# A change to a kernel

A Trainium2 kernel in raw Bass. Each change is traced through the code before it is run; then its result is given, and at the end why.

## The inputs

From the reference program:

~~~python
D_MODEL = 1024
BATCH = 1
SEQ = 256
DEPTH = 2
HEAD_DIM = 64
HEADS_PER_GROUP = 8
DILATION_GROUPS = ((128, 1), (512, 4), (2048, 16))
N_GROUPS = len(DILATION_GROUPS)
ATTN_WIDTH = N_GROUPS * HEADS_PER_GROUP * HEAD_DIM
ATTN_OUT_WIDTH = HEADS_PER_GROUP * HEAD_DIM
CONV_CH = D_MODEL
CONV_WIDTH = 31
D_FF = ((8 * D_MODEL // 3 + 255) // 256) * 256
IN_WIDTH = 3 * ATTN_WIDTH + 2 * CONV_CH + 2 * D_MODEL
ROPE_THETA = 10000.0
Q_BLOCK = 128
EPS = 1e-6
NEG = -1e30
MIX_WIDTH = D_MODEL
FOURIER_WIDTH = MIX_WIDTH // 2
N_HEADS = (MIX_WIDTH - FOURIER_WIDTH) // HEAD_DIM
N_KV_HEADS = 2
KV_GROUP = N_HEADS // N_KV_HEADS
WINDOW = 128
BLOCK = 128
D_FF_2 = 2816
CONV_WIDTH_2 = 3
Q_COLS = N_HEADS * HEAD_DIM
KV_COLS = N_KV_HEADS * HEAD_DIM
IN_COLS = FOURIER_WIDTH + Q_COLS + 2 * KV_COLS
_drawn_inputs = setup_inputs
def setup_inputs(seed=0):
    out = dict(first_inputs(seed))
    for name, value in second_inputs(seed + 1).items():
        if name != "x":
            out[name + "_2"] = value
    return out
def setup_inputs(seed=0):
    import zlib
    import numpy as np
    out = dict(_drawn_inputs(seed))
    spreads = {}
    factors = {'ffn1_norm': 3.976,
     'mix_norm': 4.738,
     'q_norm': 8.0,
     'k_norm': 8.0,
     'conv_ln_g': 3.813,
     'conv_ln_b': 3.227,
     'ffn2_norm': 4.735,
     'norm1_2': 3.7,
     'b_fourier_2': 3.787,
     'q_norm_2': 8.0,
     'k_norm_2': 8.0,
     'sink_2': 8.0,
     'g_fourier_out_2': 6.17,
     'g_attn_out_2': 5.374,
     'norm2_2': 5.554,
     'conv_b_2': 5.508}
    for name, (base, spread) in spreads.items():
        noise = np.random.default_rng([zlib.crc32(name.encode()), seed]).standard_normal(out[name].shape)
        drawn = base * np.exp(spread * noise) if base else spread * noise
        out[name] = __import__('jax').numpy.asarray(drawn.astype(out[name].dtype))
    for name, factor in factors.items():
        out[name] = (out[name] * factor).astype(out[name].dtype)
    return out
~~~

## The kernel

This version passes the check below. Parts that the changes do not touch are left out, as marked.

~~~python
import math
import numpy as np
import concourse.bass as bass
from concourse import mybir
F32 = mybir.dt.float32
F32R = mybir.dt.float32r
ALU = mybir.AluOpType
ACT = mybir.ActivationFunctionType
AX = mybir.AxisListType
P = 128
D = 1024
S = 256
KT = D // P
L = 2
DFF = 2816
JT = DFF // P
# ... lines 17 to 20 left out
TAPS = 31
HALF = TAPS // 2
EPS = 1e-6
NEG = -1e30
TAPS_GLU, TAPS_QK, TAPS_V, TAPS_HEAD = 7, 6, 8, 16
SLOTS = 3
# ... lines 27 to 40 left out
FFN2_0 = WOUT0 + 8
# ... lines 42 to 52 left out
P1 = {}
P2 = {}
def _columns(table, spec):
    at = 0
    for name, n in spec:
        table[name] = at
        at += n
    return at
NP1 = _columns(P1, [("ffn1", 8), ("mix", 8), ("ffn2", 8), ("final", 8), ("glu_b", 16), ("qk_b", 24),
                    ("gate_b", 16), ("qk_g", 6), ("conv_w", 8 * TAPS), ("conv_b", 8), ("ln_g", 8),
                    ("ln_b", 8), ("proj_b", 8)])
NP2 = _columns(P2, [("norm1", 8), ("q_g", 1), ("k_g", 1), ("sink", 8), ("four_b", 4), ("four_g", 4),
# ... lines 65 to 71 stand in the diff
GATE_BANKS = (2, 7)
# ... lines 73 to 85 left out
ADDED = tuple(range(QK0, QK0 + 12)) + tuple(range(GATE0, GATE0 + 6))
ADDED_IN = tuple(sum(c % SLOTS == s for c in ADDED) for s in range(SLOTS))
# ... lines 88 to 91 left out
class Count:
# ... lines 93 to 96 left out
    def at(self, name, ahead=0):
        v = self.n.get(name, 0) + ahead
        for reg, per in self.loops:
            if per.get(name, 0):
                v = reg * per[name] + v
        return v
    def up(self, name, k=1):
        self.n[name] = self.n.get(name, 0) + k
        self.followed.add(name)
        return self.at(name)
    def enter(self, reg, per):
        self.loops.append((reg, per))
        before = dict(self.n), self.followed
# ... lines 110 to 112 left out
        before = dict(self.n), self.followed
# ... lines 114 to 118 left out
    def leave(self, before, times):
        _, per = self.loops.pop()
        before, outer = before
# ... lines 122 to 127 left out
_FFN_LOOP = dict(hi=3, lo=3, pe=3, slot=3, load0=16, load1=16, load2=16, half=1, up=2, silu=2, prod=2,
                 hidhi=2, hid=2)
PER_FFN1 = dict(_FFN_LOOP)
# ... lines 131 to 134 left out
def _ffns(n):
    return dict(half=n * (PAIRS - 1), up=n * JT, silu=n * JT, prod=n * JT, hidhi=n * JT, hid=n * JT,
# ... lines 137 to 147 stand in the diff
    o=4, yc=4, asq=4, asum=1, astat=1, astd=1, uhi=2, uh=2, dft=1, ghi=4, g=4, seq=1, fhi=2, f=2, yf=2, fsum=1, fstat=1,
    fstd=1, mf=4, mixhi=4, mixh=4, wo=1, tap0=JT, conv3=JT, link=1 + 2 * 2 + 3 + 1 + 8 + 1 + 2 + 1 + 2 + 1 + 1 + JT)
class Semaphores:
    NAMES = ("const", "prmld", "gains", "xld0", "xld1", "xld2", "xld3", "load0a", "hi0a", "lo0a", "bv", "mask1", "mask2",
             "spread2", "hi", "lo", "pe", "x", "sq", "stat", "std", "h32", "hhi", "h", "prm", "silu", "prod", "hidhi", "hid",
             "half", "sig", "u", "z", "zg", "turn0", "turn1", "turn2", "zsq", "qstat", "qvar", "qstd", "qrstd", "qbc", "bg", "rot",
# ... lines 154 to 160 stand in the diff
    state = {"at": -(-nc.sbuf_base // 64) * 64}
    def sb(name, shape, dt, at=None):
        size = int(np.prod(shape[1:])) * 4
        if at is None:
            at = state["at"]
            state["at"] += -(-size // 64) * 64
        return nc.alloc_sbuf_tensor_at(name, shape, dt, offset=at)
# ... lines 168 to 172 left out
    h_lo = sb("h_lo", [P, KT, S], F32R)
# ... lines 174 to 179 stand in the diff
    prm_all = sb("prm_all", [P, L * (NP1 + NP2)], F32)
    prm = sb("prm", [P, max(NP1, NP2)], F32)
    qk_bg = sb("qk_bg", [P, 4 * QK_CHUNKS], F32)
    gate_hb = sb("gate_hb", [P, 16], F32)
    std = sb("std", [P, 2, S], F32)
    rstd = sb("rstd", [P, 2, S], F32)
    small = sb("small", [P, 96], F32)
    at_a = state["at"]
# ... lines 188 to 190 left out
    at_v = state["at"]
    v_sb = sb("v", [P, 2, GROUPS * 512], F32)
    hid_hi = sb("hid_hi", [P, 2, S], F32R, at_v)
    hid_lo = sb("hid_lo", [P, 2, S], F32R, at_v + 2048)
    silu_t = sb("silu_t", [P, 2, S], F32, at_v + 4096)
# ... lines 196 to 201 stand in the diff
    n_lo = sb("n_lo", [P, KT, S], F32R, at_u + KT * S * 4)
# ... lines 203 to 217 left out
    last_hi = sb("last_hi", [P, 2, S], F32R, at_t)
    last_lo = sb("last_lo", [P, 2, S], F32R, at_t + 2048)
    end_hi = sb("end_hi", [P, 2, S], F32R, at_t + 4096)
    end_lo = sb("end_lo", [P, 2, S], F32R, at_t + 6144)
# ... lines 222 to 228 left out
    epsv = sb("epsv", [P, S], F32, at_a + 14336)
    pt2 = sb("pt2", [P, 2, 4, P], F32, at_a + 16384)
    ya = sb("ya", [P, 4, S], F32, at_a + 20480)
# ... lines 232 to 237 stand in the diff
    c3 = sb("c3", [P, 2, 2, S], F32, at_a + 6144)
    g_hi = sb("g_hi", [P, 2, 2, 512], F32R, at_u)
    g_lo = sb("g_lo", [P, 2, 2, 512], F32R, at_u + 8192)
    yf = sb("yf", [P, 4, S], F32, at_u + 16384)
# ... lines 242 to 244 left out
    psum = nc.alloc_psum_tensor("bank", [P, 8, 512], F32)
    bank = [psum[:, i, :] for i in range(8)]
    ident = const[:, C["ident"]:C["ident"] + P]
# ... lines 248 to 254 stand in the diff
        return t.rearrange("p (j s) -> p j s", j=2)
    def natural(t):
        return t.rearrange("p (i e) -> p e i", e=2)
    def evens_first(t):
        return t.rearrange("p (e i) -> p e i", e=2)
    def sp_program(sp):
        cnt = Count({})
        def chunk(c, src, half):
            sp.wait_ge(sem["lo"], cnt.up("lo"))
            w = CW // 2 if half else CW
            sp.dma_start(raw[:, c % SLOTS, 0:w], src[:, 0:w]).then_inc(load[c % SLOTS], 16)
# ... lines 266 to 322 left out
    def pe_program(pe):
        cnt = Count(dict(lo=SLOTS))
        first = {}
        mm = nc.tensor.matmul
        def mm3(out, w_hi, w_lo, a_hi, a_lo, start=False):
# ... lines 328 to 330 left out
        def take(name, k=1):
            pe.wait_ge(sem[name], cnt.up(name, k))
        def tile(part, c, i, n=P):
            return part[:, c % SLOTS, i * P:i * P + n]
        def gates_and_values(t):
# ... lines 336 to 338 left out
            for k in range(KT):
# ... lines 340 to 347 left out
                for j in range(2):
# ... lines 349 to 355 stand in the diff
                take("lo")
            for k in range(nk):
                if by_halves and k == KT // 2:
                    take("lo")
                if added and k == KT // 2:
# ... lines 361 to 382 stand in the diff
            mm(bank[7][:, 0:S], ones, xsq[:, 0, :], start=True, stop=True).then_inc(sem["stat"], 1)
# ... lines 384 to 386 left out
        def down(c, first=False, of_hi=hid_hi, of_lo=hid_lo):
            take("lo")
            for k in range(2):
                take("hid")
# ... lines 391 to 397 stand in the diff
                for k in range(2):
# ... lines 399 to 413 stand in the diff
                pairs(cb + (4 if early else 3), bank[1], 0, KT, n_hi, n_lo, True)
                if not early:
                    down(cb + 4, first)
            pairs(cb, bank[0], 0, KT, n_hi, n_lo, True, ready="h", by_halves=by_halves)
            pairs(cb + 1, bank[1], 0, KT, n_hi, n_lo, True, stat_after=4 if by_halves else 2 if early else 3)
            cnt.up("sq", 4)
            times = PAIRS - 3 if early else PAIRS - 4
            two_tiles(True)
            with pe.Fori(0, times) as i:
                before = cnt.enter(i, per)
                two_tiles(False)
                cnt.leave(before, times)
            if early:
                c = cb + FFN_CHUNKS - 4
                take("up")
                pairs(c, bank[0], 0, KT, n_hi, n_lo, True)
# ... lines 430 to 436 stand in the diff
                    take("up")
# ... lines 438 to 444 stand in the diff
                take("z")
# ... lines 446 to 453 left out
            for c in spread_at(i):
                if c == 0:
                    take("qrstd")
                if c >= 2:
                    pe.wait_ge(sem["qk"], first["qk"] + c - 1)
# ... lines 459 to 507 left out
        def value_chunk(j, c, a_hi_all, a_lo_all, ready=None):
            g = j // 2
            take("lo")
            for k in range(4):
# ... lines 512 to 514 left out
                for st in range(2):
                    a_hi, a_lo = (t[:, kt, st * P:(st + 1) * P] for t in (a_hi_all, a_lo_all))
# ... lines 517 to 519 left out
        def both_stats():
            take("ssum")
            mm(bank[7][:, 0:S], ones, xsq[:, 0, :], start=True, stop=True)
            for st in range(2):
                last = mm(bank[6][:, st:st + 1], xsq[:, 0, st * P:(st + 1) * P], ones[:, 0:1], start=True, stop=True)
# ... lines 525 to 533 stand in the diff
                if j == 1:
# ... lines 535 to 585 left out
            for p in range(4):
                if p >= 2:
                    pe.wait_ge(sem["mix"], cnt.at("mix", p - 1))
                for e in range(2):
                    pairs(PROJ0 + 4 + 2 * p + e, bank[4 + p % 2], 4 * e, 4, s_hi, s_lo, e == 0,
# ... lines 591 to 597 stand in the diff
                for k in range(k0, k1):
                    if ready and k % 2 == 0:
# ... lines 600 to 628 left out
            last.then_inc(sem["stat"], 1)
# ... lines 630 to 686 left out
        def attention(h, quarter):
# ... lines 688 to 693 left out
            elif quarter == 4:
                values2(h)
# ... lines 696 to 703 stand in the diff
                    take("h")
                last = mm3(bank[0][:, 0:S], tile(hi, B_K, k), tile(lo, B_K, k), n_hi[:, k, :], n_lo[:, k, :], start=(k == 0))
            last.then_inc(sem["pe"], 1)
            def in_q0(quarter):
                if quarter == 2:
                    raw_stats()
# ... lines 710 to 721 stand in the diff
                    last = mm3(bank[0][:, st * P:(st + 1) * P], a_hi, a_lo, tile(hi, B_V, k), tile(lo, B_V, k),
# ... lines 723 to 751 left out
        def dft_part(c, k, st):
            a_hi, a_lo = (t[:, k, st * P:(st + 1) * P] for t in (f_hi, f_lo))
# ... lines 754 to 812 left out
                    mm(bank[4][:, 0:S], ones, ysq[:, 0, :], start=True, stop=True).then_inc(sem["fstat"], 1)
# ... lines 814 to 829 left out
                last.then_inc(sem["wo" if m == 0 else "pe"], 1)
# ... lines 831 to 845 left out
    def act_program(act):
        cnt = Count(dict(pe=SLOTS))
        now = {"x": x, "wide": sq}
        fn = nc.scalar.activation
        def take(name, k=1):
            act.wait_ge(sem[name], cnt.up(name, k))
        def split(c, half=False, added=False):
# ... lines 853 to 857 left out
            if added:
                act.wait_ge(sem["hi"], cnt.at("hi", 1))
                fn(lo[:, s, CW // 2:CW], hi[:, s, CW // 2:CW].bitcast(F32), ACT.Copy, scale=-1.0).then_inc(sem["minus"], 1)
            cnt.up("hi")
# ... lines 862 to 875 stand in the diff
        def scaled_high(p):
            take("h32")
            fn(n_hi[:, 2 * p:2 * p + 2, :], now["wide"][:, 2 * p:2 * p + 2, :], ACT.Copy).then_inc(sem["hhi"], 1)
        def squares(p):
            take("x")
            fn(xsq[:, 2 * p:2 * p + 2, :], now["x"][:, 2 * p:2 * p + 2, :], ACT.Square).then_inc(sem["sq"], 1)
        def projection(c0, half):
            for m in range(KT):
                split(c0 + m + 2, half(c0 + m + 2))
                take("pe")
# ... lines 886 to 895 stand in the diff
            take("up")
# ... lines 897 to 900 left out
        def last_hidden(u):
            take("prod")
            fn(last_hi[:, u, :], prod_t[:, u, :], ACT.Copy).then_inc(sem["hidhi"], 1)
# ... lines 904 to 916 stand in the diff
            with act.Fori(0, PAIRS - 2) as i:
                before = cnt.enter(i, PER_FFN1)
                split(cb + 4)
                silu1(0)
                take("pe")
                split(cb + 5)
                take("half")
                hidden(0)
                take("pe")
                split(cb + 6)
                silu1(1)
                take("pe")
                hidden(1)
                cnt.leave(before, PAIRS - 2)
            c = cb + FFN_CHUNKS - 4
            split(c + 2)
            silu1(0)
            last_hidden(0)
            split(c + 3)
            silu1(1)
            last_hidden(1)
            split(c + 4)
            split(c + 5)
            cnt.up("half")
            cnt.up("pe", 4)
        def qk_step1(i):
            take("pe")
            if i < 2 * QK_CHUNKS:
                src = bank[(QK0 + i) % 3]
                if i >= 3:
                    take("rope")
                for j in range(2):
                    t = qk_tile(i) + j
                    last = fn(zt[:, i % 3, 0, j, :], src[:, j * S:(j + 1) * S], ACT.Identity, scale=col(P1, "qk_g", qk_gain(i)),
                              bias=qk_bg[:, t:t + 1])
# ... lines 952 to 985 left out
        def first_inputs():
            scaled_high(0)
            first_high(0)
            scaled_high(1)
            first_high(1)
            scaled_high(2)
            scaled_high(3)
            act.wait_ge(load[1], 16)
            fn(hi[:, 1, :], raw[:, 1, :], ACT.Copy).then_inc(sem["hi"], 1)
            for p in range(4):
                squares(p)
            take("prm")
        def layer1(l):
            if l == 0:
                first_inputs()
# ... lines 1001 to 1008 stand in the diff
            take("pe")
            split(VA0 + 3)
            take("pe")
            load_sqrt()
# ... lines 1013 to 1018 stand in the diff
                take("h32")
                fn(h_hi[:, 2 * p:2 * p + 2, :], sq[:, 2 * p:2 * p + 2, :], ACT.Copy).then_inc(sem["hhi"], 1)
# ... lines 1021 to 1090 left out
            def mix_high(p):
                take("mix")
                fn(h_hi[:, 2 * p:2 * p + 2, :], sq[:, 2 * p:2 * p + 2, :], ACT.Copy).then_inc(sem["mixhi"], 1)
# ... lines 1094 to 1096 left out
                split(PROJ0 + 9 + 2 * p, True)
# ... lines 1098 to 1104 stand in the diff
                last = fn(c3[:, u, e, :], ub[:, u, e, 0:S], ACT.Identity, scale=at(4 * e), bias=at(4 * e + 3))
# ... lines 1106 to 1121 left out
                def at(u):
                    return lambda q: prm[:, bass.ds(i * 16 + (P2["conv"] + 16 + 8 * u + q), 1)]
# ... lines 1124 to 1160 left out
        def head_inputs(i):
            take("pe")
            nt, at = (1, 0) if i == 0 else (2, 2 * i - 1)
            src = two(bank[i])[:, 0:nt, :]
# ... lines 1165 to 1169 left out
        def exps2(h):
            for i in range(4):
                take("nm")
                at = 4 * h + i
                src = p2[:, h % 2, i // 2, i % 2, 0:S + 1]
                fn(src, src, ACT.Exp, scale=-1.0, bias=nmx[:, at:at + 1], accum_out=den[:, at:at + 1]).then_inc(sem["p"], 1)
# ... lines 1176 to 1180 left out
        def y_out(h):
            act.wait_ge(sem["o"], cnt.at("o", 1))
            fn(ysq[:, h, :], bank[6][:, 0:S], ACT.Square).then_inc(sem["asq"], 1)
            fn(ya[:, h, :], bank[6][:, 0:S], ACT.Copy).then_inc(sem["yc"], 1)
        def dft_high(st, part):
            src = bank[st] if part == 0 else bank[(2, 7)[st]]
            fn(g_hi[:, st, part, :], src[:, :], ACT.Copy, scale=small[:, 94 + st:95 + st]).then_inc(sem["ghi"], 1)
        def mix_high(tiles, src):
# ... lines 1189 to 1207 stand in the diff
            split(B_DFT0)
# ... lines 1209 to 1255 left out
                last.then_inc(sem["yf"], 1)
            split(B_WO0 + 2)
            take("fstat")
            fn(std[:, 1, :], bank[4][:, 0:S], ACT.Sqrt, scale=1.0 / 512, bias=eps).then_inc(sem["fstd"], 1)
# ... lines 1260 to 1274 left out
        act.dma_start(prm[:, 0:KT], d["prm"][:, P1["ffn1"]:P1["ffn1"] + KT]).then_inc(sem["gains"], 16)
        for p in range(4):
            act.dma_start(x[:, 2 * p:2 * p + 2, :], d["x"][:, 2 * p:2 * p + 2, :]).then_inc(sem[f"xld{p}"], 16)
        act.dma_start(prm_all[:, :], d["prm"]).then_inc(sem["prmld"], 16)
        act.dma_start(const[:, :], d["const"][:, 0:C["mask1"]]).then_inc(sem["const"], 16)
# ... lines 1280 to 1283 left out
        for l in range(L):
# ... lines 1285 to 1294 stand in the diff
        now = {"x": x, "wide": sq}
        start = {}
        roped = {}
        def take(name, k=1):
            v.wait_ge(sem[name], cnt.up(name, k))
        def pe_after(c):
            return start["pe"] + (c + 1)
        def link(ins):
            ins.then_inc(sem["link"], 1)
            v.wait_ge(sem["link"], cnt.up("link"))
# ... lines 1305 to 1311 left out
            return v.tensor_tensor(out, full, high.bitcast(F32), ALU.subtract).then_inc(sem[name], 1)
# ... lines 1313 to 1329 stand in the diff
                return prm_all[:, at:at + 1]
            return col(table, gain, t)
        def scale_x(p, table, gain):
            take("x")
            for j in range(2):
                t = 2 * p + j
                last = v.tensor_scalar(now["wide"][:, t, :], now["x"][:, t, :], gain_of(table, gain, t), None, ALU.mult)
            last.then_inc(sem["h32"], 1)
        def scaled_low(p):
            take("hhi")
            low_part(n_lo[:, 2 * p:2 * p + 2, :], now["wide"][:, 2 * p:2 * p + 2, :], n_hi[:, 2 * p:2 * p + 2, :], "h")
# ... lines 1341 to 1344 left out
            v.tensor_tensor(xsq[:, 0, :], xsq[:, 0, :], xsq[:, 1, :], ALU.add).then_inc(sem["ssum"], 1)
# ... lines 1346 to 1348 left out
        def up(u, c, out):
            v.wait_ge(sem["pe"], c)
            v.tensor_tensor(out, two(bank[u][:, :]), rstd[:, 0, :].unsqueeze(1).broadcast_to([P, 2, S]), ALU.mult)\
                .then_inc(sem["up"], 1)
        def product(u, value_of):
            take("silu")
            v.tensor_tensor(prod_t[:, u, :], silu_t[:, u, :], value_of[:, u, 1, :], ALU.mult).then_inc(sem["prod"], 1)
# ... lines 1356 to 1361 left out
        def end_hidden(u):
            take("hidhi")
            low_part(end_lo[:, u, :], prod_t[:, u, :], end_hi[:, u, :], "hid")
# ... lines 1365 to 1370 stand in the diff
                    take("dpair")
                else:
                    v.wait_ge(sem["pe"], pe_after(c))
                add_to_x(2 + p, p, factor)
        def scaled_residual(c, factor, table, gain):
            for p in range(4):
                if p < 3:
                    take("dpair")
                else:
                    v.wait_ge(sem["pe"], pe_after(c))
                add_to_x(2 + p, p, factor)
                scale_x(p, table, gain)
# ... lines 1383 to 1394 stand in the diff
                if m % 2:
                    v.wait_ge(sem["pe"], pe_after(c0 + m))
# ... lines 1397 to 1400 left out
            v.wait_ge(sem["pe"], pe_after(c0 + KT - 1))
            add_to_x(OUT_BANKS[3], 3, factor)
# ... lines 1403 to 1419 stand in the diff
                split(cb + 4)
                up(0, i * 3 + after0, up_t[:, 0, :, :])
                product(0, up_t)
                split(cb + 5)
                hidden(0)
                split(cb + 6)
                up(1, i * 3 + (after0 + 2), up_t[:, 1, :, :])
                product(1, up_t)
                hidden(1)
                cnt.leave(before, PAIRS - 2)
            c = cb + FFN_CHUNKS - 4
            split(c + 2)
            up(0, pe_after(c), up_t[:, 0, :, :])
            product(0, up_t)
            split(c + 3)
            last_hidden(0)
# ... lines 1436 to 1446 stand in the diff
            both = zt[:, i % 3, :, :, :]
# ... lines 1448 to 1451 left out
        def qk_scale(c, late=False):
# ... lines 1453 to 1456 left out
            v.tensor_tensor(t, norm_of, t, ALU.mult).then_inc(sem["qk"], 1)
# ... lines 1458 to 1466 left out
        def conv_taps(u_done):
            for q in range(4):
                v.wait_ge(sem["u"], u_done + (2 * q + 2))
                before = [None, None]
                for k in range(TAPS):
                    for j in range(2):
                        t = 2 * q + j
                        src = upad[:, t, k:k + S]
# ... lines 1475 to 1477 left out
                        else:
                            v.wait_ge(sem["link"], before[j])
                            ins = v.scalar_tensor_tensor(cv[:, t, :], src, w, cv[:, t, :], ALU.mult, ALU.add)
                        if k < TAPS - 1:
                            ins.then_inc(sem["link"], 1)
# ... lines 1483 to 1486 left out
        def add_values(g, c, scale=None):
# ... lines 1488 to 1504 left out
        def first_inputs():
            def arrived(p):
                v.wait_ge(sem[f"xld{p}"], 16)
                v.sem_inc(sem["x"], 1)
                scale_x(p, P1, "ffn1")
            v.wait_ge(sem["gains"], 16)
            arrived(0)
            scaled_low(0)
            arrived(1)
            first_low(0)
            scaled_low(1)
            arrived(2)
            first_low(1)
            scaled_low(2)
            arrived(3)
            scaled_low(3)
            v.wait_ge(sem["hi"], 2)
# ... lines 1522 to 1539 stand in the diff
            take("std")
# ... lines 1541 to 1545 left out
            for p in range(4):
                n32 = sq[:, 2 * p:2 * p + 2, :]
                v.tensor_tensor(n32, n32, rstd[:, 0, :].unsqueeze(1).broadcast_to([P, 2, S]), ALU.mult)\
                    .then_inc(sem["h32"], 1)
# ... lines 1550 to 1651 left out
            for p in range(4):
                v.wait_ge(sem["pe"], pe_after(PROJ0 + 5 + 2 * p))
# ... lines 1654 to 1659 left out
                v.tensor_tensor(sq[:, 2 * p:2 * p + 2, :], t1[:, :, :], t2[:, :, :], ALU.add).then_inc(sem["mix"], 1)
                if p < 3:
                    split(PROJ0 + 8 + 2 * p, True)
                mix_low(p)
# ... lines 1664 to 1672 stand in the diff
                last = v.scalar_tensor_tensor(c3[:, u, e, :], ub[:, u, e, 1:S + 1], at(4 * e + 1), c3[:, u, e, :],
# ... lines 1674 to 1696 left out
                def at(u):
                    return lambda q: prm[:, bass.ds(i * 16 + (P2["conv"] + 16 + 8 * u + q), 1)]
# ... lines 1699 to 1779 left out
        def dft_low(st, part):
            take("ghi")
            src = bank[st] if part == 0 else bank[(2, 7)[st]]
# ... lines 1783 to 1787 left out
        def mix_half(i, src, gain, tiles):
            link(v.reciprocal(rstd[:, i, :], std[:, i, :]))
            for b in range(2):
                for t in (2 * b, 2 * b + 1):
                    last = v.scalar_tensor_tensor(src[:, t, :], src[:, t, :], col(P2, gain, t), rstd[:, i, :], ALU.mult, ALU.mult)
                last.then_inc(sem["mf"], 1)
# ... lines 1794 to 1800 left out
        def layer2(l):
            start["pe"] = cnt.at("pe")
            roped["rope"] = cnt.at("rope")
            v.tensor_copy(prm[:, 0:NP2], prm_all[:, L * NP1 + l * NP2:L * NP1 + (l + 1) * NP2]).then_inc(sem["prm"], 1)
            take("prm")
# ... lines 1806 to 1814 stand in the diff
            head_var(0)
# ... lines 1816 to 1820 left out
            v.wait_ge(sem["pe"], pe_after(B_V))
            for st in range(2):
                last = v.tensor_scalar(v2[:, st, :], bank[0][:, st * P:(st + 1) * P], small[:, 94 + st:95 + st], None, ALU.mult)
# ... lines 1824 to 1829 stand in the diff
            normed2(0, 0)
# ... lines 1831 to 1846 left out
            dft_low(0, 0)
# ... lines 1848 to 1853 stand in the diff
            normed2(3, 1)
# ... lines 1855 to 1862 left out
            v.tensor_tensor(ysq[:, 0, :], ysq[:, 0, :], ysq[:, 3, :], ALU.add).then_inc(sem["asum"], 1)
# ... lines 1864 to 1873 left out
            mix_half(1, yf, "four_g", 0)
            split(B_WO0 + 3, True)
            split(B_WO0 + 4, True)
            take("wo")
            pair_done(0)
            scaled_low(0)
            v.wait_ge(sem["pe"], pe_after(B_WO0 + 2))
            pair_done(1)
            split(B_FFN0)
            scaled_low(1)
            v.wait_ge(sem["pe"], pe_after(B_WO0 + 3))
            pair_done(2)
            v.wait_ge(sem["pe"], pe_after(B_WO0 + 4))
# ... lines 1887 to 1890 left out
            now["layer"] = l + 1
# ... lines 1892 to 1903 stand in the diff
            cnt.end(before, PER_LAYER2)
    def pool_program(pool):
        cnt = Count({})
        for l in range(L):
            layer = cnt.begin()
            for c in ADDED:
                pool.wait_ge(sem["minus"], cnt.up("minus"))
                pool.dma_start(lo[:, c % SLOTS, CW // 2:CW], d["w1"][l * CHUNKS1 + c][:, CW // 2:CW], accum_op=ALU.add)\
                    .then_inc(sem[f"added{c % SLOTS}"], 16)
            cnt.end(layer, dict(minus=len(ADDED)))
    with nc.Block() as block:
        @block.sync
        def _(sp):
# ... lines 1917 to 1921 left out
        def _(pe):
            pe_program(pe)
        @block.scalar
        def _(act):
            act_program(act)
        @block.vector
        def _(v):
            dve_program(v)
        @block.gpsimd
        def _(pool):
# ... lines 1932 to 1937 left out
def _pair_chunks(w, tile_pairs, k0=0, nk=None):
    t = _tiles(w, w.shape[0] // P, w.shape[1] // P)
    nk = nk or t.shape[0]
# ... lines 1941 to 1955 left out
def _constants():
# ... lines 1957 to 1973 left out
    for qt in range(2):
# ... lines 1975 to 1979 left out
        at = C["mask1"] + qt * 2 * S
        c[:, at:at + 2 * S] = np.where(np.concatenate(valid, axis=1), 0, NEG)
# ... lines 1982 to 1988 stand in the diff
    half = np.zeros((HD, ROWS * HD), np.float32)
# ... lines 1990 to 1995 left out
def _layout(i):
    w1, bv, prm = [], [], []
# ... lines 1998 to 2022 left out
        gains = np.concatenate([np.tile(i["q_norm"][l], (1, 2)), np.tile(i["k_norm"][l], (1, 2))]).T
# ... lines 2024 to 2042 left out
        wo = i["w_o_2"][l]
# ... lines 2044 to 2050 left out
        cw, cb = i["conv_w_2"][l], i["conv_b_2"][l]
# ... lines 2052 to 2070 left out
~~~

## The check

Each version is built for the chip and then run in the instruction-level simulator with its race detector on. The run must end, and the outputs must be finite and agree with the reference within bounds. A version can fail by a data race, a semaphore race, a deadlock, NaN or inf, wrong values, a read of memory that it has not written, or a refusal by the build. The simulator fills memory that was never written with NaN and refuses most reads of bytes that still belong to an earlier tile. The race detector takes semaphore waits and drains, with what follows from them, as order. Queue order serves between TensorE's matmuls and transposes, except in the row-tile case below; on another engine it does not order a compute instruction's write after an earlier compute instruction's read, whatever the distance. It also counts as data races, when nothing orders them, two engines on one PSUM bank and 32-partition quadrant, reads included; two matmuls from different row tiles of one tiling mode into one bank and quadrant; and two Pool instructions in which different Q7 cores both read or both write the same 16 partitions, the cores being counted from each operand's start partition. A wait on an engine's compute instruction covers its earlier compute instructions. Most reads of SBUF or PSUM bytes last written under another tensor's name are refused, padding included.

## Change 1, to the kernel above

~~~diff
--- before.py
+++ after.py
@@ -65,7 +65,7 @@
                     ("attn_g", 4), ("norm2", 8), ("conv", JT * 8)])
 C = {}
 NCONST = _columns(C, [("ident", P), ("ones", P), ("heads", P), ("rot", P), ("cos1", S), ("sin1", S),
-                      ("cos2", S), ("sin2", S), ("eps", 1),
+                      ("cos2", S), ("sin2", S), ("eps", 1), ("eps2", 1),
                       ("sums", 2 * HD - 2), ("mask1", 4 * S), ("mask2", 2 * S)])
 V_BANKS = ((0, 1), (2, 3), (0, 1))
 PROJ_BANKS = (0, 2, 3, 7)
@@ -137,11 +137,11 @@
                 dpair=3 * n)
 PER_LAYER1 = dict(
     _stream(CHUNKS1), **_ffns(2), minus=len(ADDED), added0=16 * ADDED_IN[0], added1=16 * ADDED_IN[1],
-    added2=16 * ADDED_IN[2], x=16, sq=16, stat=4, std=4, h32=16, hhi=16, h=16, prm=1,
+    added2=16 * ADDED_IN[2], x=12, sq=12, stat=3, std=3, h32=16, hhi=16, h=16, prm=1,
     bv=32, sig=8, u=8, z=12, qstat=12, qstd=2, qrstd=2, qbc=12, zg=12, turn0=4 * 64, turn1=4 * 64, turn2=4 * 64, rope=12, qk=12, bg=1, v=3, gate=8,
     s=16, nm=16, p=16, rd=8, pn=16, pt=16, ptc=16, o=8, yc=4, ythi=2, yth=2,
     conv=8, mu=1, cc=8, csq=4, cvar=1, cstd=1, cn=4, cs=4, cshi=4, csh=4, mix=4, mixhi=4, mixh=4,
-    ssum=3, link=2 * 3 + 1 + 2 * 2 + KT * (TAPS - 1) + 12 + 2 + 4)
+    ssum=3, link=2 * 3 + 2 * 2 + KT * (TAPS - 1) + 12 + 2 + 4)
 PER_LAYER2 = dict(
     _stream(CHUNKS2), **_ffns(1), x=8, sq=8, ssum=2, stat=2, std=2, h32=8, hhi=8, h=8, prm=1,
     z=3, zsq=3, qstat=2, qvar=2, qstd=2, qrstd=2, rot=3, rope=3, qbc=3, qk=3, v=1, s=4, nm=16, p=16, pn=8, pt=8, ptc=8,
@@ -154,7 +154,7 @@
              "rope", "qk", "v", "gate", "s", "nm", "p", "pt", "ptc", "o", "ythi", "yth", "conv", "mu", "cc", "csq", "cvar",
              "cstd", "cn", "cs", "cshi", "csh", "mix", "mixhi", "mixh", "link", "out", "up", "tap0", "dpair", "conv3",
              "uhi", "uh", "dft", "ghi", "g", "seq", "fhi", "f", "ssum", "rd", "pn", "yc", "asq", "asum", "astat", "astd",
-             "yf", "fsum", "fstat", "fstd", "mf", "wo", "minus", "added0", "added1", "added2")
+             "yf", "fsum", "fstat", "fstd", "mf", "wo", "fgain", "psq", "plink", "psum", "pstat", "pstd", "minus", "added0", "added1", "added2")
 def build(nc, d):
     sem = {n: nc.alloc_semaphore("s_" + n) for n in Semaphores.NAMES}
     load = [nc.alloc_semaphore(f"s_load{i}") for i in range(SLOTS)]
@@ -174,6 +174,7 @@
     sq = sb("sq", [P, KT, S], F32)
     const = sb("const", [P, C["mask1"]], F32)
     eps = const[:, C["eps"]:C["eps"] + 1]
+    eps2 = const[:, C["eps2"]:C["eps2"] + 1]
     at_m = state["at"]
     mask_f = sb("mask_f", [P, 2, 2 * S], F32)
     mask2 = sb("mask2", [P, 2, S], F32, at_m)
@@ -196,6 +197,7 @@
     prod_t = sb("prod_t", [P, 2, S], F32, at_v + 6144)
     up_t = sb("up_t", [P, 2, 2, S], F32, at_v + 8192)
     xsq = sb("xsq", [P, KT, S], F32, at_a + 16384)
+    psq = sb("psq", [P, KT, S], F32, at_a)
     at_u = state["at"]
     upad = sb("upad", [P, KT, UPW], F32)
     n_hi = sb("n_hi", [P, KT, S], F32R, at_u)
@@ -232,6 +234,7 @@
     zz = sb("zz", [P, 5, S], F32, at_v)
     r1 = sb("r1", [P, 2, S], F32, at_v + 5120)
     r2 = sb("r2", [P, 2, S], F32, at_v + 7168)
+    fin = sb("fin", [P, 2, S], F32, at_v + 9216)
     p2 = sb("p2", [P, 2, 2, 2, S + 4], F32, at_t + 2048)
     zsq2 = sb("zsq2", [P, 2, S], F32, at_t)
     ub = sb("ub", [P, 2, 2, S + 2], F32, at_a)
@@ -248,7 +251,7 @@
     ones = const[:, C["ones"]:C["ones"] + P]
     heads = const[:, C["heads"]:C["heads"] + P]
     rot = const[:, C["rot"]:C["rot"] + P]
-    nmx, den, rden, _, nsink = (small[:, 16 * i:16 * i + 16] for i in range(5))
+    nmx, den, rden, fgain, nsink = (small[:, 16 * i:16 * i + 16] for i in range(5))
     def col(table, name, i=0):
         return prm[:, table[name] + i:table[name] + i + 1]
     def two(t):
@@ -349,7 +352,8 @@
                     last = mm3(out[:, j * S:(j + 1) * S], tile(hi, c, 2 * k + j), tile(lo, c, 2 * k + j),
                                h_hi[:, k, :], h_lo[:, k, :], start=(k == 0 and j == 0))
             last.then_inc(sem["pe"], 1)
-        def pairs(c, out, k0, nk, a_hi, a_lo, start, ready=None, stat_after=None, by_halves=False, added=False):
+        def pairs(c, out, k0, nk, a_hi, a_lo, start, ready=None, stat_after=None, by_halves=False, added=False,
+                  final_after=None):
             if by_halves:
                 pe.wait_ge(sem["lo0a"], 1)
             else:
@@ -361,22 +365,17 @@
                     take(f"added{c % SLOTS}", 16)
                 if k == stat_after:
                     summed_stat()
+                if k == final_after:
+                    final_stat(bank[6][:, 0:S], 1)
                 if ready and k % 2 == 0:
                     take(ready)
                 for j in range(2):
                     last = mm3(out[:, j * S:(j + 1) * S], tile(hi, c, 2 * k + j), tile(lo, c, 2 * k + j),
                                a_hi[:, k0 + k, :], a_lo[:, k0 + k, :], start=start and k == 0 and j == 0)
             last.then_inc(sem["pe"], 1)
-        def stat_pair(p, squares):
-            take("sq")
-            for j in range(2):
-                last = mm(bank[7][:, 0:S], ones, squares[:, 2 * p + j, :], start=(p + j == 0),
-                          stop=(p == 3 and j == 1), skip_group_check=True)
-            if p == 3:
-                last.then_inc(sem["stat"], 1)
-        def spare_products(n):
-            for _ in range(n):
-                mm(bank[6][:, 0:S], ones, const[:, C["cos1"]:C["cos1"] + S], start=True, stop=True)
+        def final_stat(out, seam):
+            pe.wait_ge(sem["psum"], seam)
+            mm(out, ones, psq[:, 0, :], start=True, stop=True).then_inc(sem["pstat"], 1)
         def summed_stat():
             take("ssum")
             pe.wait_ge(sem["const"], 16)
@@ -391,7 +390,7 @@
                 for m in range(KT):
                     last = down_tile(c, k, m, of_hi, of_lo, start=first and k == 0 and m % 2 == 0)
                 last.then_inc(sem["half" if k == 0 else "pe"], 1)
-        def last_down(c, norm_follows, of_hi, of_lo):
+        def last_down(c, of_hi, of_lo):
             take("lo")
             take("hid", 2)
             for m in range(KT):
@@ -399,15 +398,10 @@
                     last = down_tile(c, k, m, of_hi, of_lo)
                 if m % 2:
                     last.then_inc(sem["dpair" if m < KT - 1 else "pe"], 1)
-                    if norm_follows and m >= 5:
-                        stat_pair((m - 5) // 2, sq)
-            if norm_follows:
-                stat_pair(2, sq)
-                stat_pair(3, sq)
-        def ffn(cb, per, early, norm_follows=False, by_halves=False):
+        def ffn(cb, per, early, by_halves=False, carried=False):
             def two_tiles(first):
                 take("up")
-                pairs(cb + 2, bank[0], 0, KT, n_hi, n_lo, True)
+                pairs(cb + 2, bank[0], 0, KT, n_hi, n_lo, True, final_after=4 if first and carried else None)
                 if early:
                     down(cb + 3, first)
                 take("up")
@@ -430,7 +424,7 @@
                 take("up")
                 pairs(c + 1, bank[1], 0, KT, n_hi, n_lo, True)
                 down(c + 2)
-                last_down(c + 3, norm_follows, last_hi, last_lo)
+                last_down(c + 3, last_hi, last_lo)
             else:
                 c = cb + FFN_CHUNKS - 7
                 for j in range(4):
@@ -438,7 +432,7 @@
                     pairs(c + j, bank[j % 2], 0, KT, n_hi, n_lo, True)
                 down(c + 4)
                 down(c + 5, False, last_hi, last_lo)
-                last_down(c + 6, norm_follows, end_hi, end_lo)
+                last_down(c + 6, end_hi, end_lo)
             cnt.up("up", 2)
         def qk_tail1(i):
             if 1 <= i <= 2 * QK_CHUNKS:
@@ -525,9 +519,7 @@
             last.then_inc(sem["stat"], 1)
         def layer1(l):
             first["qk"] = cnt.at("qk")
-            if l:
-                spare_products(15)
-            ffn(0, PER_FFN1, True, by_halves=l == 0)
+            ffn(0, PER_FFN1, True, by_halves=l == 0, carried=l > 0)
             cnt.up("sq", 4)
             for j in range(4):
                 value_chunk(j, VA0 + j, n_hi, n_lo, "h" if j < 2 else None)
@@ -591,7 +583,7 @@
                           ready="csh" if p == 0 else None)
             cnt.up("mix", 4)
             project(WOUT0)
-            ffn(FFN2_0, PER_FFN1, True, norm_follows=True)
+            ffn(FFN2_0, PER_FFN1, True)
         def project(c0):
             def part(m, k0, k1, ready=False):
                 c = c0 + m
@@ -696,8 +688,6 @@
         def layer2(l):
             first["qk"] = cnt.at("qk")
             first["rope"] = cnt.at("rope")
-            if l == 0:
-                spare_products(10)
             take("lo")
             for k in range(KT):
                 if k % 2 == 0:
@@ -710,12 +700,16 @@
                     head_stats(0)
                     turned(0)
             def in_q1(quarter):
+                if quarter == 1 and l == 0:
+                    final_stat(bank[0][:, S:2 * S], 2)
                 if quarter == 2:
                     head_stats(1)
                     turned(1)
             chunk_quarters(B_Q0, bank[1], in_q0)
             chunk_quarters(B_Q0 + 1, bank[2], in_q1)
             take("lo")
+            if l == 0:
+                pe.wait_ge(sem["pstd"], 2)
             for k in range(KT):
                 for st in range(2):
                     a_hi, a_lo = (t[:, k, st * P:(st + 1) * P] for t in (n_hi, n_lo))
@@ -862,14 +856,27 @@
         def load_sqrt():
             act.wait_ge(sem["const"], 16)
             fn(small[:, 90:91], eps, ACT.Sqrt)
-        def final_norm():
-            load_sqrt()
-            for p in range(4):
-                take("x")
-                fn(sq[:, 2 * p:2 * p + 2, :], x[:, 2 * p:2 * p + 2, :], ACT.Square).then_inc(sem["sq"], 1)
-            act.wait_ge(sem["const"], 16)
-            take("stat")
-            fn(std[:, 0, :], bank[7][:, 0:S], ACT.Sqrt, scale=1.0 / D, bias=eps).then_inc(sem["std"], 1)
+        def final_gains():
+            for l in range(L):
+                gains = slice(l * NP1 + P1["final"], l * NP1 + P1["final"] + KT)
+                fn(fgain[:, l * KT:(l + 1) * KT], prm_all[:, gains], ACT.Square).then_inc(sem["fgain"], 1)
+            act.wait_ge(sem["fgain"], L)
+            fn(fgain, fgain, ACT.Sqrt, bias=eps).then_inc(sem["fgain"], 1)
+        def fused_input(p, l):
+            scaled_high(p)
+            take("x")
+            if l == 0 and p == 0:
+                act.wait_ge(sem["fgain"], L + 1)
+            for t in (2 * p, 2 * p + 1):
+                out, src = xsq[:, t, :], x[:, t, :]
+                if l == L - 1:
+                    out, src = natural(out), evens_first(src)
+                last = fn(out, src, ACT.Square, scale=fgain[:, l * KT + t:l * KT + t + 1])
+            last.then_inc(sem["sq"], 1)
+            fn(psq[:, 2 * p:2 * p + 2, :], x[:, 2 * p:2 * p + 2, :], ACT.Square).then_inc(sem["psq"], 1)
+        def final_std(out, src, seam):
+            act.wait_ge(sem["pstat"], seam)
+            fn(out, src, ACT.Sqrt, scale=1.0 / D, bias=eps).then_inc(sem["pstd"], 1)
         def scaled_input(p):
             scaled_high(p)
             squares(p)
@@ -886,10 +893,10 @@
                 if m % 2 == 0 and m:
                     scaled_input(m // 2 - 1)
             scaled_input(3)
-        def scaled_std():
+        def scaled_std(floor=eps):
             load_sqrt()
             take("stat")
-            fn(std[:, 0, :], bank[7][:, 0:S], ACT.Sqrt, scale=1.0 / D, bias=eps).then_inc(sem["std"], 1)
+            fn(std[:, 0, :], bank[7][:, 0:S], ACT.Sqrt, scale=1.0 / D, bias=floor).then_inc(sem["std"], 1)
         def silu(u, gate_of):
             fn(silu_t[:, u, :], gate_of[:, u, 0, :], ACT.Silu).then_inc(sem["silu"], 1)
         def silu1(u):
@@ -904,13 +911,16 @@
         def end_hidden(u):
             take("prod")
             fn(end_hi[:, u, :], prod_t[:, u, :], ACT.Copy).then_inc(sem["hidhi"], 1)
-        def ffn1(cb):
+        def ffn1(cb, carried=False):
             split(cb + 2)
-            scaled_std()
+            scaled_std(eps2 if carried else eps)
             silu1(0)
             take("pe")
             split(cb + 3)
             hidden(0)
+            if carried:
+                load_sqrt()
+                final_std(std[:, 1, :], bank[6][:, 0:S], 1)
             silu1(1)
             take("pe")
             hidden(1)
@@ -1001,8 +1011,8 @@
             else:
                 take("prm")
                 for p in range(4):
-                    scaled_input(p)
-            ffn1(0)
+                    fused_input(p, l - 1)
+            ffn1(0, l > 0)
             for p in range(4):
                 scaled_input(p)
             split(VA0 + 2)
@@ -1013,6 +1023,8 @@
             take("stat")
             fn(std[:, 0, :], bank[7][:, 0:S], ACT.Sqrt, scale=1.0 / D, bias=eps)
             fn(small[:, 92:94], bank[6][:, 0:2], ACT.Sqrt, scale=1.0 / D, bias=eps).then_inc(sem["std"], 1)
+            if l == 0:
+                final_gains()
             split(VA0 + 4)
             take("pe")
             for p in range(4):
@@ -1098,7 +1110,6 @@
             mix_high(3)
             projection(WOUT0, half_chunk_1)
             ffn1(FFN2_0)
-            final_norm()
         def tap0(u, at):
             take("up")
             for e in range(2):
@@ -1189,19 +1200,25 @@
             for b in range(2):
                 take("mf")
                 high_part(h_hi[:, tiles + 2 * b:tiles + 2 * b + 2, :], src[:, 2 * b:2 * b + 2, :], "mixhi")
-        def layer2():
+        def layer2(l):
             for p in range(4):
-                scaled_input(p)
+                if l == 0:
+                    fused_input(p, L - 1)
+                else:
+                    scaled_input(p)
+            now["wide"] = x
             split(B_Q0 + 1)
             take("prm")
             head_inputs(0)
             load_sqrt()
             take("stat")
-            fn(small[:, 92:94], bank[4][:, 0:2], ACT.Sqrt, scale=1.0 / D, bias=eps).then_inc(sem["std"], 1)
+            fn(small[:, 92:94], bank[4][:, 0:2], ACT.Sqrt, scale=1.0 / D, bias=eps if l else eps2).then_inc(sem["std"], 1)
             split(B_V, True)
             split(B_U0)
             head_inputs(1)
             head_std(0)
+            if l == 0:
+                final_std(fin[:, 0, :], bank[0][:, S:2 * S], 2)
             split(B_U0 + 1)
             head_inputs(2)
             take("pe")
@@ -1285,10 +1302,11 @@
             before = cnt.begin()
             layer1(l)
             cnt.end(before, PER_LAYER1)
-        now["x"], now["wide"] = sq, x
+        now["x"] = sq
         for l in range(L):
             before = cnt.begin()
-            layer2()
+            now["wide"] = sq if l == 0 else x
+            layer2(l)
             cnt.end(before, PER_LAYER2)
     def dve_program(v):
         cnt = Count(dict(pe=SLOTS))
@@ -1313,17 +1331,34 @@
         def norm_low(p):
             take("hhi")
             low_part(h_lo[:, 2 * p:2 * p + 2, :], sq[:, 2 * p:2 * p + 2, :], h_hi[:, 2 * p:2 * p + 2, :], "h")
-        def final_norm(last_layer):
-            cnt.up("sq", 4)
-            take("std")
-            link(v.reciprocal(rstd[:, 0, :], std[:, 0, :]))
-            for p in range(4):
-                for t in (2 * p, 2 * p + 1):
-                    out, src, scale = x[:, t, :], x[:, t, :], rstd[:, 0, :]
-                    if last_layer:
-                        out, src, scale = natural(sq[:, t, :]), evens_first(src), evens_first(scale)
-                    last = v.scalar_tensor_tensor(out, src, col(P1, "final", t), scale, ALU.mult, ALU.mult)
-                last.then_inc(sem["x"], 1)
+        def final_sum(seam):
+            v.wait_ge(sem["psq"], 4 * seam)
+            for n, w in enumerate((4, 2)):
+                v.tensor_tensor(psq[:, 0:w, :], psq[:, 0:w, :], psq[:, w:2 * w, :], ALU.add).then_inc(sem["plink"], 1)
+                v.wait_ge(sem["plink"], 3 * (seam - 1) + n + 1)
+            v.tensor_tensor(psq[:, 0, :], psq[:, 0, :], psq[:, 1, :], ALU.add).then_inc(sem["psum"], 1)
+        def final_rstd(out, src, seam):
+            v.wait_ge(sem["pstd"], seam)
+            v.reciprocal(out, src).then_inc(sem["plink"], 1)
+            v.wait_ge(sem["plink"], 3 * seam)
+        def final_scale(l, rstd_f, tiles):
+            for t in tiles:
+                at = l * NP1 + P1["final"] + t
+                out, part, scale = x[:, t, :], x[:, t, :], rstd_f
+                if l == L - 1:
+                    out, part, scale = natural(sq[:, t, :]), evens_first(part), evens_first(scale)
+                v.scalar_tensor_tensor(out, part, prm_all[:, at:at + 1], scale, ALU.mult, ALU.mult)
+        def fused_scale(p, l):
+            take("x")
+            at = l * NP1 + P1["final"]
+            next_at = (l + 1) * NP1 + P1["ffn1"] if l < L - 1 else L * NP1 + P2["norm1"]
+            for t in (2 * p, 2 * p + 1):
+                out, part = sq[:, t, :], x[:, t, :]
+                if l == L - 1:
+                    out, part = natural(out), evens_first(part)
+                last = v.tensor_scalar(out, part, prm_all[:, at + t:at + t + 1], prm_all[:, next_at + t:next_at + t + 1],
+                                       ALU.mult, ALU.mult)
+            last.then_inc(sem["h32"], 1)
         def gain_of(table, gain, t):
             if table is P2 and gain == "norm1":
                 at = L * NP1 + now["layer"] * NP2 + P2["norm1"] + t
@@ -1365,6 +1400,17 @@
         def add_to_x(b, p, factor):
             part = now["x"][:, 2 * p:2 * p + 2, :]
             v.scalar_tensor_tensor(part, two(bank[b][:, :]), factor, part, ALU.mult, ALU.add).then_inc(sem["x"], 1)
+        def fused_residual(c, factor, l):
+            for p in range(4):
+                if p < 3:
+                    take("dpair")
+                else:
+                    v.wait_ge(sem["pe"], pe_after(c))
+                add_to_x(2 + p, p, factor)
+                fused_scale(p, l)
+                if p:
+                    scaled_low(p - 1)
+            scaled_low(3)
         def residual(c, factor):
             for p in range(4):
                 if p < 3:
@@ -1383,12 +1429,6 @@
                 if p:
                     scaled_low(p - 1)
             scaled_low(3)
-        def prepare(table, gain):
-            for p in range(4):
-                scale_x(p, table, gain)
-                if p:
-                    scaled_low(p - 1)
-            scaled_low(3)
         def projection(c0, half, factor, table, gain):
             for m in range(KT - 1):
                 split(c0 + m + 2, half(c0 + m + 2))
@@ -1403,17 +1443,21 @@
             scale_x(3, table, gain)
             split(c0 + KT + 1, half(c0 + KT + 1))
             scaled_low(3)
-        def ffn1(cb, gain=None):
+        def ffn1(cb, l, gain=None, carried=False):
             summed_squares()
             split(cb + 2)
             scaled_rstd()
             up(0, pe_after(cb), up_t[:, 0, :, :])
+            if carried:
+                final_sum(1)
             product(0, up_t)
             split(cb + 3)
             hidden(0)
             up(1, pe_after(cb + 1), up_t[:, 1, :, :])
             product(1, up_t)
             hidden(1)
+            if carried:
+                final_rstd(rstd[:, 1, :], std[:, 1, :], 1)
             with v.Fori(0, PAIRS - 2) as i:
                 after0 = pe_after(cb + 2)
                 before = cnt.enter(i, PER_FFN1)
@@ -1436,11 +1480,13 @@
             up(1, pe_after(c + 1), up_t[:, 1, :, :])
             product(1, up_t)
             last_hidden(1)
+            if carried:
+                final_scale(l - 1, rstd[:, 1, :], range(KT))
             split(c + 4)
             if gain:
                 scaled_residual(c + 3, 0.5, P1, gain)
             else:
-                residual(c + 3, 0.5)
+                fused_residual(c + 3, 0.5, l)
             split(c + 5)
         def rope1(i, turns):
             take(f"turn{i % 3}", 64)
@@ -1522,18 +1568,16 @@
             v.tensor_tensor(lo[:, 1, :], raw[:, 1, :], hi[:, 1, :].bitcast(F32), ALU.subtract).then_inc(sem["lo"], 1)
             v.wait_ge(sem["prmld"], 16)
             v.tensor_copy(prm[:, 0:NP1], prm_all[:, 0:NP1]).then_inc(sem["prm"], 1)
-            take("prm")
+            v.wait_ge(sem["prm"], 1)
         def layer1(l):
             start["pe"] = cnt.at("pe")
-            if l == 0:
-                first_inputs()
-            else:
-                v.wait_ge(sem["x"], cnt.at("x", 4))
+            if l:
                 v.tensor_copy(prm[:, 0:NP1], prm_all[:, l * NP1:(l + 1) * NP1]).then_inc(sem["prm"], 1)
                 take("prm")
-                prepare(P1, "ffn1")
+            else:
+                cnt.up("prm")
             roped["rope"] = cnt.at("rope")
-            ffn1(0, "mix")
+            ffn1(0, l, "mix", carried=l > 0)
             summed_squares()
             split(VA0 + 2)
             split(VA0 + 3)
@@ -1664,9 +1708,7 @@
                 if p < 3:
                     split(PROJ0 + 9 + 2 * p, True)
             projection(WOUT0, half_chunk_1, 0.5, P1, "ffn2")
-            ffn1(FFN2_0)
-            cnt.up("x", 4)
-            final_norm(l == L - 1)
+            ffn1(FFN2_0, l)
         def conv3(u, at):
             take("tap0")
             for e in range(2):
@@ -1806,9 +1848,11 @@
             link(v.tensor_scalar(nsink[:, 0:HEADS], prm[:, P2["sink"]:P2["sink"] + HEADS], -1.0, None, ALU.mult))
             summed_squares()
             split(B_Q0 + 1)
+            if l == 0:
+                final_sum(2)
             rope2(0)
             take("std")
-            v.tensor_scalar(epsv[:, :], bank[3][:, 0:S], EPS / D, EPS * EPS, ALU.mult, ALU.add)
+            v.tensor_scalar(epsv[:, :], bank[3][:, 0:S], EPS / D, EPS * EPS if l else EPS * EPS * EPS, ALU.mult, ALU.add)
             link(v.reciprocal(small[:, 94:96], small[:, 92:94]))
             split(B_V, True)
             split(B_U0)
@@ -1824,6 +1868,8 @@
             last.then_inc(sem["v"], 1)
             head_var(1)
             if l == 0:
+                final_rstd(fin[:, 1, :], fin[:, 0, :], 2)
+                final_scale(L - 1, fin[:, 1, :], range(2))
                 v.wait_ge(sem["mask2"], 16)
             scaled_min2(0)
             rope2(2)
@@ -1848,6 +1894,8 @@
             dft_low(1, 0)
             split(B_WF)
             scaled_min2(3)
+            if l == 0:
+                final_scale(L - 1, fin[:, 1, :], range(2, KT))
             dft_low(0, 1)
             dft_low(1, 1)
             normed2(3, 0)
@@ -1892,12 +1940,12 @@
             ffn2(B_FFN0)
         v.sem_inc(sem["lo"], SLOTS)
         cnt.up("hi", 2)
+        first_inputs()
         for l in range(L):
             before = cnt.begin()
             layer1(l)
             cnt.end(before, PER_LAYER1)
         now["x"], now["wide"], now["layer"] = sq, x, 0
-        prepare(P2, "norm1")
         for l in range(L):
             before = cnt.begin()
             layer2(l)
@@ -1982,7 +2030,7 @@
         q = (qt * P + i)[:, None]
         at = C["mask2"] + qt * S
         c[:, at:at + S] = np.where(np.abs(q - np.arange(S)[None, :]) <= 128, 0, NEG)
-    c[:, C["eps"]] = EPS
+    c[:, C["eps"]], c[:, C["eps2"]] = EPS, EPS * EPS
     c[:, C["sums"] + HD - 2:C["sums"] + HD] = (i[:, None] // HD == np.arange(2)[None, :])
     return c
 def _spread():
~~~

### Trace

1. The hunks in order.
   - `C`: adds column `eps2`.
   - `PER_LAYER1`: x, sq go 16 to 12, stat, std 4 to 3, link loses 1.
   - `NAMES`: six semaphores added.
   - Tensors: `psq` at `at_a` (8192 bytes), `fin` at `at_v + 9216`, `fgain` = `small[:, 48:64]`.
   - PE: `final_after`, `final_stat` into `bank[6][:, 0:S]` and `bank[0][:, S:2 * S]`; `stat_pair`, `spare_products` and `norm_follows` go; a `pstd` wait before the B_V products.
   - ACT: `final_gains`, `fused_input`, `final_std`, a floor for the std; `final_norm` goes.
   - DVE: `final_sum`, `final_rstd`, `final_scale`, `fused_scale`, `fused_residual`; `prepare` and `final_norm` go; `first_inputs` moves before the loop.
   - Host: `c[:, C["eps2"]] = EPS * EPS`.

2. Arithmetic. With y = x·r·g, the next norm of y equals x·g / sqrt(mean((xg)²) + eps/r²), and eps/r² = eps·mean(x²) + eps². The code keeps only eps². The dropped part is about 1e-6 relative when the final gain is near 1; no factor for it is listed. `fgain` is sqrt(g² + eps), used inside Square, so its sign does not matter. In layer 2, `EPS / D` times the raw sum plus `EPS * EPS * EPS` matches the same scaling. No wrong value appears here.

3. Counts. DVE takes x four times in `first_inputs`, before `begin`, then 4 + 4 + 4 = 12 per layer: mid residual, projection, `fused_scale`. ACT takes four at the start of a layer, four after the first FFN, four in `projection`: 12. hhi stays 16 for DVE (4 residual, 4 attention norm, 4 projection, 4 fused). PE's sq is three `cnt.up("sq", 4)`, 12. prm is waited as the literal 1 in `first_inputs`, then `cnt.up("prm")` in layer 0, so the per-layer 1 holds. The constants agree.

4. New semaphores. `psq` reaches 4 for seam 1 and 8 for seam 2; DVE waits `4 * seam`. `plink`: 1, 2, 3 then 4, 5, 6, matching `3 * (seam - 1) + n + 1` and `3 * seam`. `psum`, `pstat` and `pstd` are 1 and 2. `fgain` is 2, then 3 = L + 1. Each has one incrementing engine, so no wait can be met by the wrong increment.

5. Could ACT read `prm_all` before its load? `final_gains` follows `take("prm")`, and DVE increments prm only after `v.wait_ge(sem["prmld"], 16)`. Ordered. `fgain` columns 48 to 63 miss 90 to 95 and `nsink` at 64.

6. Bank 6 at seam 1. The FFN uses 0, 1, 2 to 5 and 7, so 6 is free. ACT reads it after pstat; `final_rstd` waits pstd before the DVE loop, whose `up` PE needs before it goes on towards `both_stats`. Ordered.

7. Bank 0 at seam 2. PE writes columns S to 2S while ACT may still read K from columns 0 to S in `head_inputs(0)`: same bank and quadrants. PE runs `head_stats(0)` and `turned(0)` in Q0, before Q1's `final_stat`. Their waits are in left-out lines; nothing printed contradicts them. `pe.wait_ge(sem["pstd"], 2)` orders ACT's read before V overwrites. Does that wait deadlock? ACT reaches `final_std` after `split(B_V)`, `split(B_U0)`, `head_inputs(1)` and `head_std(0)`; these need Q0 and `head_stats(1)` in Q1, both before V on PE. No cycle.

8. `fin` spans `at_v` + 9216 to 11264, clear of `r2`, which ends at 9216. It overlaps layer 1's `up_t`, dead by then. `fin[:, 0]` is written by ACT and `fin[:, 1]` by the reciprocal before they are read. Other layer 2 tensors at `at_a` stand in left-out lines, so overlap with `psq` there is not judged.

9. `sq` at seam 2. `fused_scale` writes `sq` in natural order, and ACT and DVE split it from there (`now["wide"] = sq if l == 0`). `final_scale(L - 1, ...)` later overwrites `sq` after `pe_after(B_V)`. PE has taken h for all four pairs by then, so both earlier readers are finished. The result is used by `pair_done` after `take("wo")`, and the DVE increments of `g` in between reach DVE again through PE. Closed.

10. `x` at seam 1, layer 1, the FFN tail on DVE: `last_hidden(1)`, `final_scale(l - 1, rstd[:, 1, :], range(KT))`, `split(c + 4)`, then `scaled_residual`: `take("dpair")`, `add_to_x(2, 0, 0.5)`. `final_scale` reads and writes `x[:, t, :]` in place for t = 0 to 7, with no `then_inc`. `add_to_x` then reads and writes `x[:, 0:2, :]`. Does a wait in between cover `final_scale`?

11. The dpair increment comes from PE's `last_down(c + 3)`. Its waits are `take("lo")` for chunk c + 3, from DVE's `split(c + 3)`, and `take("hid", 2)`, the last from `last_hidden(1)`. Both DVE instructions come before `final_scale`, so dpair can arrive while its multiplies run. `split(c + 4)` awaits ACT's high part. ACT's stream there is `last_hidden(1)`, `split(c + 4)`: it awaits prod and, for the slot, PE's earlier chunk, nothing DVE issues after `final_scale`. The body of `split` is left out, but nothing printed makes `final_scale`'s completion known to any engine.

12. Does issue order help? The Trainium skill's Vector engine page says a same-engine read after a write is not made safe by the drain and needs a semaphore, though it reports one intervening op removing the stale read on silicon. The check is stricter: off TensorE, queue order does not order a write after an earlier read at any distance. `add_to_x` writes the `x` that `final_scale` reads. For p = 0 this pair is unordered; from p = 1 the `take("x")` in `scale_x` covers the earlier DVE work, so only tiles 0 and 1 are exposed. The removed code passed new `x` values through an x increment and a take; those waits went with it.

13. Weighing. The race at `add_to_x(2, 0, ...)` after `final_scale` in layer 1 holds on every schedule, since no semaphore connects the two. Values would likely be right, and no hang or refusal shows. The forecast is a data race on `x`; the remaining doubt is the left-out body of `split`.

Verdict before the run: it fails with a data race (chance of passing: 17 in 100).

### Result

The version deadlocked.

~~~text
DeadlockException: Deadlock detected!
simulate(): machine quiescent with 52 timeline(s) still parked — deadlock:
  core 0 I-11979: parked on SemWait { wait: SyncWait { sync_type: semaphore, id: 124, ant_name: Some("s_prm"), wait_mode: sem_ge_imm, wait_value: Some(2), wait_reg: None }, receive_overhead_ns: 4 }
  core 0 I-14632: parked on SemWait { wait: SyncWait { sync_type: semaphore, id: 122, ant_name: Some("s_hhi"), wait_mode: sem_ge_imm, wait_value: Some(17), wait_reg: None }, receive_overhead_ns: 7 }
  core 0 I-16779: parked on SemWait { wait: SyncWait { sync_type: semaphore, id: 204, ant_name: Some("s_minus"), wait_mode: sem_ge_imm, wait_value: Some(19), wait_reg: None }, receive_overhead_ns: 8 }
  core 0 I-16840: parked on SemWait { wait: SyncWait { sync_type: semaphore, id: 115, ant_name: Some("s_lo"), wait_mode: sem_ge_reg, wait_value: None, wait_reg: Some("SP_tmp_397") }, receive_overhead_ns: 0 }
[cut]
~~~

## Trying a fix

The message parks waits at `s_prm` 2 and `s_hhi` 17. ACT's second `take("prm")` stands before its `fused_input` calls in layer 1. DVE has counted hhi four times in `first_inputs`, then 4 + 4 + 4 in layer 0, so 17 is `scaled_low(0)` in `fused_residual`. That needs ACT's `scaled_high(0)`, behind the prm wait; DVE's second prm increment comes only after `fused_residual`. The change moved this preparation ahead of the copy. ACT must therefore serve the four pairs first; they read `fgain`, not `prm`. Layer 2 already takes prm after them. Keeping the copy late also protects `prm` from ACT's older reads. Separately, steps 10 to 12 found the unordered `x` accesses: `final_scale` must precede `last_hidden(1)`, whose hid increment PE awaits before dpair.

~~~diff
--- before.py
+++ after.py
@@ -1010,7 +1010,7 @@
                 first_inputs()
             else:
-                take("prm")
                 for p in range(4):
                     fused_input(p, l - 1)
+                take("prm")
             ffn1(0, l > 0)
             for p in range(4):
@@ -1480,7 +1480,7 @@
             up(1, pe_after(c + 1), up_t[:, 1, :, :])
             product(1, up_t)
-            last_hidden(1)
             if carried:
                 final_scale(l - 1, rstd[:, 1, :], range(KT))
+            last_hidden(1)
             split(c + 4)
             if gain:
~~~

ACT can now supply hhi 17 to 20, after which DVE copies the gains and raises prm to 2. The moved multiplies are covered by the later hid increment, PE's wait and dpair, so `add_to_x` follows them. No count or allocation changes. The main risk is a fault hidden so far: `psq` shares bytes with layer 2 tensors in left-out lines, and bank 0 is shared at seam 2. That leaves the odds roughly even. Chance of passing: 62 in 100.

The patched version passed the check.

The pass confirms the moved `take("prm")`; the reorder was never tried alone (the patched version was not run on a chip). Both faults are cured. "`final_scale` must precede `last_hidden(1)`" is too strong: an increment on its last multiply, awaited before `scaled_residual`, would also serve. That hid comes from DVE's `last_hidden` rests on a left-out body. With the reorder, PE's `last_down` also waits for the eight multiplies.

## Why change 1 failed

Two engines deadlock when each first waits for an increment that the other issues after its own wait; the totals may still agree. This follows from the code and the message. Before the change the same `take("prm")` was safe, because DVE copied `prm` first and only then ran `prepare(P1, "ffn1")`, where the hhi waits were. A chip would hang too: the Trainium skill's page on hangs names unsatisfiable semaphore waits as a cause.

The trace in hindsight. No step visited ACT's `take("prm")` ahead of `fused_input`. Step 3 counted prm and hhi totals and took agreement for safety. Step 5 considered only prm's first increment. Step 7 tested one cycle, at `pstd`. Step 13's "no hang" was therefore untested, and it is false. The unchanged `take("prm")` line printed in that hunk, read with DVE's hhi waits in `fused_residual`, would have shown the cycle.

Step 2 is also false where it says "The code keeps only eps²": no term is dropped. `fn(fgain, fgain, ACT.Sqrt, bias=eps)` makes the gain sqrt(g² + eps), so the square already carries eps·mean(x²), and `eps2` supplies the rest.

The race of steps 10 to 12 was never reported by a run, since the deadlock comes first. The printed lines do leave it open. The patched version does not have it: `final_scale` now precedes `last_hidden(1)`.

To carry over. When a change moves one engine's work ahead of an increment it issues, matching semaphore totals is not enough: for each wait on that increment in another engine, check that the increment does not now come after a wait on work behind it.
